# A change to a kernel

A Trainium2 kernel in raw Bass. Each change is traced through the code before it is run; then its result is given, and at the end why.

## The inputs

From the reference program:

~~~python
D_MODEL = 1024
BATCH = 1
SEQ = 256
DEPTH = 2
A_HEADS = 16
A_KV_HEADS = 4
A_HEAD_DIM = 64
A_REP = A_HEADS // A_KV_HEADS
IDX_HEADS = 8
IDX_DIM = 64
IDX_TOPK_MAX = 256
Q_BLOCK = 128
A_Q = A_HEADS * A_HEAD_DIM
A_KV = A_KV_HEADS * A_HEAD_DIM
A_IN = A_Q + 2 * A_KV + IDX_HEADS * IDX_DIM + IDX_DIM + IDX_HEADS
A_SPLITS = (A_Q, A_Q + A_KV, A_Q + 2 * A_KV, A_Q + 2 * A_KV + IDX_HEADS * IDX_DIM,
            A_Q + 2 * A_KV + IDX_HEADS * IDX_DIM + IDX_DIM)
B_HEADS = 4
B_DK = D_MODEL // 2 // B_HEADS
B_DV = D_MODEL // B_HEADS
B_GATE_RANK = 16
B_GATE_TAU = 16.0
B_CHUNK = 64
B_QK = B_HEADS * B_DK
B_V = B_HEADS * B_DV
B_IN = 2 * B_QK + 2 * B_V + B_GATE_RANK
B_SPLITS = (B_QK, 2 * B_QK, 2 * B_QK + B_V, 2 * B_QK + 2 * B_V)
D_FF = 4 * D_MODEL
ROPE_THETA = 500000.0
ROT_DIM = A_HEAD_DIM // 4
LN_EPS = 1e-5
RMS_EPS = 1e-6
DN_ALPHA = (2 * DEPTH) ** 0.25
DN_BETA = (8 * DEPTH) ** -0.25
N_A_LAYERS = (DEPTH + 1) // 2
N_B_LAYERS = DEPTH // 2
N_MIXERS = 2
def setup_inputs(seed=0):
    out = dict(first_inputs(seed))
    for name, value in second_inputs(seed + 1).items():
        if name != "x":
            out[name + "_2"] = value
    return out
def setup_inputs(seed=0):
    import zlib
    import numpy as np
    out = dict(_drawn_inputs(seed))
    spreads = {}
    factors = {'b_b_a': 7.078,
     'b_g_norm': 8.0,
     'mla_q_norm_2': 8.0,
     'mla_kv_norm_2': 8.0,
     'hgrn_lb_logits_2': 8.0,
     'hgrn_out_norm_2': 5.923}
    for name, (base, spread) in spreads.items():
        noise = np.random.default_rng([zlib.crc32(name.encode()), seed]).standard_normal(out[name].shape)
        drawn = base * np.exp(spread * noise) if base else spread * noise
        out[name] = __import__('jax').numpy.asarray(drawn.astype(out[name].dtype))
    for name, factor in factors.items():
        out[name] = (out[name] * factor).astype(out[name].dtype)
    return out
~~~

## The kernel

This version passes the check below. Parts that the changes do not touch are left out, as marked.

~~~python
from contextlib import ExitStack
import numpy as np
import concourse.bass as bass
from concourse import mybir
from concourse.alu_op_type import AluOpType as ALU
F32 = mybir.dt.float32
F32R = mybir.dt.float32r
I32 = mybir.dt.int32
ACT = mybir.ActivationFunctionType
AX_X = mybir.AxisListType.X
P = 128
SEQ = 256
TT = SEQ // P
D = 1024
KD = D // P
DEPTH = 2
ALPHA = float((2 * DEPTH) ** 0.25)
# ... lines 18 to 32 left out
M_SCALE = float((M_NOPE + M_ROPE) ** -0.5)
RING = 5
# ... lines 35 to 37 left out
FG = 256
MLP_GROUPS = DFF // FG
FFN_GROUPS = DFF2 // FG
# ... lines 41 to 46 left out
PI_B = float(np.float32(np.round((TWO_PI - PI_A) * 2.0**21) / 2.0**21))
PI_C = float(np.float32(TWO_PI - PI_A - PI_B))
PI_MAX = 3.1415925
RSQRT_SEED_8 = float(0x5F3759DF - (3 << 23) - (1 << 31))
V_BA, V_QN, V_KVN, V_LB, V_ROWS = 0, 4, 6, 8, 24
LEVELS = [128, 64, 32, 16, 8, 4, 2, 1]
def inverse_frequencies():
    a = [float(np.float32(500000.0) ** np.float32(-i / 16.0)) for i in range(0, 16, 2)]
    m = [float(np.float32(10000.0) ** np.float32(-i / 64.0)) for i in range(0, 64, 2)]
    return a, m
def build(nc, t, out):
    with ExitStack() as ctx:
# ... lines 59 to 101 left out
        def bank(b, n=512):
            return ps[:, b, 0:n]
# ... lines 104 to 107 left out
        first = {}
# ... lines 109 to 117 left out
        def column_chunks(name, w, c0, count):
            for q in range(count):
                chunk(name, rows_of(w, 0, KD, c0 + FG * q, FG), KD, FG)
# ... lines 121 to 124 left out
        chunk("dsa_k", rows_of(a_in, 0, KD, A_K, FG), KD, FG)
        square_chunks("dsa_q", a_in, A_Q)
        chunk("dsa_v", rows_of(a_in, 0, KD, A_V, FG), KD, FG)
        square_chunks("dsa_o", t["a_w_o"][0])
        def mlp_chunks(layer):
            up, down = t["mlp_w_up"][layer], t["mlp_w_down"][layer]
            for q in range(MLP_GROUPS):
                chunk(f"up{layer}.{q}", rows_of(up, 0, KD, FG * q, FG), KD, FG)
# ... lines 133 to 136 left out
        def ffn_chunks(layer):
            w_in, down = t["ffn_w_in_2"][layer], t["ffn_w_down_2"][layer]
            for q in range(FFN_GROUPS):
                chunk(f"g{layer}.{q}", rows_of(w_in, 0, KD, FG * q, FG), KD, FG)
                chunk(f"u{layer}.{q}", rows_of(w_in, 0, KD, DFF2 + FG * q, FG), KD, FG)
# ... lines 142 to 151 left out
        column_chunks("gla_k", b_in, 512, 2)
# ... lines 153 to 167 left out
        for w in range(2):
            column_chunks(f"hgrn_f{w}", t["hgrn_w_in_2"][0], 1024 + 512 * w, 2)
            column_chunks(f"hgrn_q{w}", t["hgrn_w_in_2"][0], 512 * w, 2)
# ... lines 171 to 182 left out
        def _(sp):
            for tt in range(TT):
                sp.dma_start(x[:, tt, :], t["x"][0, tt * P : (tt + 1) * P, :]).then_inc(s[f"x_landed{tt}"], 16)
            for n in range(N_CHUNKS):
# ... lines 187 to 189 left out
                dst = raw[:, n % RING, 0 : k * cols].rearrange("p (k c) -> p k c", k=k)
                sp.dma_start(dst, src).then_inc(s[f"raw_landed{n % RING}"], 16)
# ... lines 192 to 228 left out
        q4 = [half(0, 0).rearrange("p (h n) -> p h n", h=4), half(0, 1).rearrange("p (h n) -> p h n", h=4)]
        k4 = [half(1, 0).rearrange("p (h n) -> p h n", h=4), half(1, 1).rearrange("p (h n) -> p h n", h=4)]
        g4 = [half(2, 0).rearrange("p (h n) -> p h n", h=4), half(2, 1).rearrange("p (h n) -> p h n", h=4)]
# ... lines 232 to 248 left out
        def block_decays(w, m):
            if m == 1:
                return g4[w].rearrange("p h n -> p (h n)")
# ... lines 252 to 260 left out
        def _(pool):
# ... lines 262 to 339 left out
            g.tensor_scalar(ikw[:, :, A_HD:A_SMALL], ikw[:, :, A_HD:A_SMALL], float(IDX_HEADS**-0.5), None, ALU.mult).then_inc(s["index_rotated"], 1)
# ... lines 341 to 423 left out
        def _(pe):
# ... lines 425 to 429 left out
            def weights(n, k, cols):
                slot = n % RING
                return [w[:, slot, 0 : k * cols].rearrange("p (k c) -> p k c", k=k) for w in (whi, wlo)]
            def take(n):
                pe.wait_ge(s["lo_done"], n + 1)
            def rows(n, k, cols, k0, total_k, outs, src=(xh, xl), operand=None):
                w = weights(n, k, cols)
# ... lines 437 to 446 left out
            def by_rows(n, k, cols, k0, total_k, outs, src=(xh, xl)):
                take(n)
# ... lines 449 to 463 left out
            def to_norm(j, downs, slots, ready):
                def part(q, tt, c):
                    w = weights(downs[q], 2, D)
# ... lines 467 to 471 left out
                for q in range(len(downs)):
                    pe.wait_ge(s["h_lo"], ready[q])
                    take(downs[q])
# ... lines 475 to 483 left out
            def by_tile(j, src, n0, done, half, j_next, side=None):
# ... lines 485 to 490 left out
                for q in range(4):
                    take(n0 + q)
# ... lines 493 to 507 left out
            def rows_chunk(j, n, tt, o, at=None, within=None):
                w = weights(n, KD, FG)
# ... lines 510 to 524 left out
            def first_two(j, n):
                b = ROWS_AT[j]
                out = lambda i, tt: ps[:, i + 2 * tt, 0:256]
                take(n)
                rows_chunk(j, n, 0, out(0, 0)).then_inc(s["rows_done"], 1)
                take(n + 1)
# ... lines 531 to 533 left out
            def columns(w, o, f0=0, f1=2):
                for f in range(f0, f1):
                    for kk in range(KD):
                        last = three(o[:, 256 * f : 256 * f + 256], [v[:, kk, P * f : P * f + P] for v in w],
                                     [v[:, kk, :] for v in (xh, xl)], kk == 0, kk == KD - 1)
                return last
            def side_by_side(n, b):
                take(n)
                w = weights(n, KD, FG)
                for f in range(2):
                    for kk in range(KD):
                        mm(bank(b + f), w[0][:, kk, P * f : P * f + P], xhl[:, kk, :, :].rearrange("p a n -> p (a n)"), start=(kk == 0), stop=False)
                    for kk in range(KD):
                        last = mm(bank(b + f, 256), w[1][:, kk, P * f : P * f + P], xh[:, kk, :], start=False, stop=(kk == KD - 1))
                last.then_inc(s["w_done"], 1)
            def turn_to_columns(j, n, o):
                for tt in range(TT):
                    turn_tile(j, x, tt)
                take(n)
                w = weights(n, KD, FG)
# ... lines 554 to 559 left out
                columns(w, o, 1).then_inc(s["w_done"], 1)
# ... lines 561 to 571 left out
            def down(n, slot, start):
                w = weights(n, 2, D)
# ... lines 574 to 578 left out
            def mlp(layer):
# ... lines 580 to 583 left out
                def hidden(g):
# ... lines 585 to 588 left out
                    side_by_side(up(g), 6 - 2 * (g % 2))
                for g in range(MLP_GROUPS - HOLD):
                    hidden(g + 2)
                    pe.wait_ge(s["h_lo"], hcount(layer, 0, g) + 1)
                    take(dn(g))
# ... lines 594 to 597 left out
            def ffn(layer):
# ... lines 599 to 606 left out
                def hidden(g):
                    if g >= 2:
                        pe.wait_ge(s["gate_summed"], (FFN_GROUPS - 1) * layer + g - 1)
                    side_by_side(gn_(g), 6)
# ... lines 611 to 614 left out
                    side_by_side(un(g), 4)
                for g in range(FFN_GROUPS - HOLD):
                    hidden(g + 1)
                    pe.wait_ge(s["h_lo"], hcount(layer, 1, g) + 1)
                    take(dn(g))
# ... lines 620 to 669 left out
            def decay_steps(c, steps):
                w = int(c == 2)
                F = decayed[w].rearrange("p (h n) -> p h n", h=4)
                for n_step in steps:
                    pe.wait_ge(s[f"operands{c}"], max(n_step, 1))
                    if n_step >= 2 or (n_step == 1 and c > 0):
                        pe.wait_ge(s[f"picked{c}"], max(n_step - 1, 1))
                    b0 = step_bank(c, n_step)
                    for h in range(4):
                        if n_step == 8:
                            last = mm(ps[:, b0, P * h : P * h + P], k4[w][:, h, 0:P], F[:, h, P:SEQ], start=True, stop=True)
                            continue
                        for tt in range(TT):
                            keys = k4[w][:, h, P * tt : P * tt + P]
                            if n_step == 0:
                                o = ps[:, b0 + h // 2, 256 * (h % 2) + P * tt : 256 * (h % 2) + P * tt + P]
                                last = mm(o, keys, q4[w][:, h, P * tt : P * tt + P], start=True, stop=True)
                            else:
                                m = LEVELS[8 - n_step]
                                o = ps[:, b0, 64 * (2 * h + tt) : 64 * (2 * h + tt) + 64].rearrange("p (b n) -> p b n", n=m)
                                last = mm(o, keys, F[:, h, P * tt : P * tt + P].rearrange("p (b e n) -> p b e n", e=2, n=m)[:, :, 1, :],
                                          start=True, stop=True)
                    last.then_inc(s[f"step_done{c}"], 1)
# ... lines 693 to 707 left out
            def ple(layer, j):
                n0 = first[f"ple{layer}"]
                parts = [v[:, P_SLOT, :].rearrange("p (k n) -> p k n", k=2) for v in (hh, hl)]
                take(n0)
# ... lines 712 to 723 left out
            take(n)
            w = weights(n, KD, A_SMALL)
# ... lines 726 to 731 left out
            take(n)
            rows(n, KD, FG, 0, KD, [(0, slice(0, FG), bank(4, FG))])
# ... lines 734 to 737 left out
            rows(n, KD, FG, 0, KD, [(1, slice(0, FG), bank(5, FG))]).then_inc(s["w_done"], 1)
# ... lines 739 to 766 left out
            by_rows(first["dsa_v"], KD, FG, 0, KD, [(tt, slice(0, FG), bank(6 + tt, FG)) for tt in range(TT)])
            def turn_queries(tt):
                pe.wait_ge(s["q_rotated"], tt + 1)
                for hf in range(2):
                    if tt == 0:
                        pe.wait_ge(s["kT_done"], hf + 1)
                    else:
                        pe.wait_ge(s["v_act" if hf == 0 else "v_dve"], 1)
                    for q in range(4):
                        last = nc.tensor.transpose(ps[:, 4 + 2 * tt + hf, P * q : P * q + P], qtok[:, tt, P * (4 * hf + q) : P * (4 * hf + q) + P], ident[:, :])
                    last.then_inc(s["q_turned"], 1)
                pe.wait_ge(s["qT_done"], 2 * tt + 2)
            turn_queries(0)
            def dsa_scores(o, b, h, n):
                return mm(o, qT[:, h // 2, b * P : b * P + P], kT[:, h // 4, h % 2, 0:n], start=True, stop=True)
            attention(ATT_UNITS, dsa_scores, lambda kt, h: kvi[:, kt, 256 + 64 * (h // 4) : 320 + 64 * (h // 4)], A_HD,
                      lambda: turn_queries(1))
            by_tile(T_DSA, y, first["dsa_o"], "acc_done", "half_done", T_X1)
            mlp(0)
            first_two(T_X2, first["gla_q"])
            n = first["gla_low"]
            take(n)
            w = weights(n, KD, B_RANK)
            for part, (w_part, x_part) in enumerate(((0, 0), (1, 0), (0, 1))):
                for kk in range(KD):
                    last = mm(ps[0:B_RANK, 0, 0:SEQ], w[w_part][:, kk, :], (xh, xl)[x_part][:, kk, :],
                              start=(part == 0 and kk == 0), stop=(part == 2 and kk == KD - 1))
            last.then_inc(s["w_done"], 1)
            turn_rows(ROWS_AT[T_X2], 1)
            pe.wait_ge(s["lowT_done"], 1)
            pe.wait_ge(s["wa2_landed"], 16)
            for h in range(4):
                last = mm(ps[:, 6 + h // 2, 256 * (h % 2) : 256 * (h % 2) + 256], wa2[:, P * h : P * h + P], alowT[:, :], start=True, stop=True)
# ... lines 800 to 808 stand in the diff
            pe.wait_ge(s["v_out"], 4)
            for q in range(4):
                square(first["gla_r"], 0, q, q + 1)
                decay_steps(0, GLA_STEPS[q + 4])
            pe.wait_ge(s["r_out"], 4)
            decay_values([0], 256)
            by_tile(T_GLA, y, first["gla_o"], "acc_done", "half_done", T_X3)
            mlp(1)
            for tt in range(TT):
                if tt == 1:
                    turn_tile(T_X4, x, 1)
                for q in range(2):
                    n = first["mla_down"] + q
                    take(n)
                    last = rows(n, 4, 512, 4 * q, KD, [(tt, slice(0, 512), bank(tt))], operand=(T_X4, tt))
                    if tt == 1:
                        last.then_inc(s["w_done"], 1)
                if tt == 0:
                    last.then_inc(s["first_latents"], 1)
            def turn_latents(tt):
                pe.wait_ge(s["lat_done"], tt + 1)
                for q in range(4):
                    last = nc.tensor.transpose(ps[:, 4 + tt, P * q : P * q + P], latn[:, tt, P * q : P * q + P], ident[:, :])
                last.then_inc(s["lat_turned"], 1)
            turn_latents(0)
            n = first["mla_down"] + 2
            take(n)
            rows(n, KD, M_ROPE, 0, KD, [(0, slice(0, M_ROPE), bank(2, M_ROPE))])
            w = weights(n, KD, M_ROPE)
            for part, (x_part, w_part) in enumerate(((xh, 0), (xh, 1), (xl, 0))):
                for kk in range(KD):
# ... lines 840 to 892 left out
            for c in range(2):
                n = first["mla_q"] + c
                take(n)
                w = [v.rearrange("p k (h d) -> p k h d", h=4) for v in weights(n, 2, 768)]
# ... lines 897 to 900 left out
            take(n)
            w = [v.rearrange("p k (h d) -> p k h d", h=4) for v in weights(n, 2, D)]
# ... lines 903 to 912 left out
            pe.wait_ge(s["kn_out"], 2)
            pe.wait_ge(s["krT_done"], 1)
            pe.wait_ge(s["qrT_done"], 1)
            logits(0)
            turn_query_parts(1)
            pe.wait_ge(s["vM_out"], 2)
            logits(1)
            n = first["mla_kv"] + 1
            take(n)
            w = [v.rearrange("p k (h d) -> p k h d", h=4) for v in weights(n, 2, D)]
            pe.wait_ge(s["qrT_done"], 2)
            heads_columns(w, 4, 2).then_inc(s["kn_done"], 1)
            heads_rows(w, 6, 2, 2 * P).then_inc(s["w_done"], 1)
            turn_probs(0)
            pe.wait_ge(s["m_read"], 1)
            pe.wait_ge(s["kn_out"], 4)
            logits(2)
            turn_probs(1)
            pe.wait_ge(s["m_read"], 2)
            logits(3)
            pe.wait_ge(s["vM_out"], 4)
            values(0)
            values(1)
            turn_probs(2)
            values(2)
            pe.wait_ge(s["m_read"], 4)
            turn_probs(3)
            turn_tile(T_MLA, y, 0)
            values(3)
            by_tile(T_MLA, y, first["mla_o"], "acc_done", "half_done", T_X5)
# ... lines 943 to 964 stand in the diff
                    decay_steps(c, HGRN_STEPS[q][c])
            pe.wait_ge(s["v_out"], 8)
            for q in range(4):
                square(first["hgrn_gate"], 0, q, q + 1)
                for c in (1, 2):
                    decay_steps(c, HGRN_STEPS[q + 4][c])
            pe.wait_ge(s["r_out"], 8)
            decay_values([1, 2], P)
            by_tile(T_HGRN, y, first["hgrn_o"], "acc_done", "half_done", T_X8)
            ffn(1)
            ple(1, T_X9)
        @block.scalar
        def _(act):
            n_step = [0]
            n_hi = [0]
            a = nc.scalar
            def step(ins):
                ins.then_inc(s["act_step"], 1)
                n_step[0] += 1
                act.wait_ge(s["act_step"], n_step[0])
            def hi_part(n):
                slot, w = n % RING, width[n]
                act.wait_ge(s[f"raw_landed{slot}"], 16 * (n // RING + 1))
                if n >= RING:
                    act.wait_ge(s["w_done"], n - RING + 1)
                a.activation(whi[:, slot, 0:w], raw[:, slot, 0:w], ACT.Copy).then_inc(s["hi_done"], 1)
            def ahead(n):
                while n_hi[0] <= min(n + LEAD, N_CHUNKS - 1):
                    hi_part(n_hi[0])
                    n_hi[0] += 1
            def until(n):
                ahead(n - LEAD)
            def turned_tile(j, tt):
                for hf in range(2):
                    u = 2 * tt + hf
                    act.wait_ge(s["turned"], 4 * j + u + 1)
                    a.activation(xh[:, 4 * hf : 4 * hf + 4, P * tt : P * tt + P],
                                 bank(4 + u).rearrange("p (k n) -> p k n", k=4), ACT.Copy).then_inc(s["turn_hi"], 1)
# ... lines 1003 to 1012 left out
            def rows_copy(j, n_last, i, tt):
# ... lines 1014 to 1017 left out
                a.activation(staged[:, i, tt, :], ps[:, i + 2 * tt, 0:256], ACT.Copy).then_inc(s["rows_out"], 1)
# ... lines 1019 to 1031 left out
            def mlp(layer):
                up = lambda g: first[f"up{layer}.{g}"]
                j = (T_X1, T_X3)[layer]
                for g in range(MLP_GROUPS):
# ... lines 1036 to 1042 left out
                    else:
                        ahead(up(g))
                        act.wait_ge(s["h_full"], MLP_GROUPS * layer + g + 1)
                        a.activation(hh[:, slot, :], buf[2][:, 512 * slot : 512 * slot + 512], ACT.Copy).then_inc(s["h_hi"], 1)
# ... lines 1047 to 1052 left out
            def ffn(layer):
                gn_, un = (lambda g, c=c: first[f"{c}{layer}.{g}"] for c in "gu")
                j = (T_X5, T_X8)[layer]
                for g in range(FFN_GROUPS):
# ... lines 1057 to 1064 left out
                    a.activation(sig, bank(4) if g == 0 else sig, ACT.Silu).then_inc(s["h_act"], 1)
                    if g == 0:
                        rows_copy(j, gn_(0) - 1, 1, 1)
                        act.wait_ge(s["p_turned"], layer + 1)
                        a.activation(hh[:, P_SLOT, :], bank(0), ACT.Copy).then_inc(s["p_hi"], 1)
# ... lines 1070 to 1072 left out
                    a.activation(hh[:, g % 3, :], prod, ACT.Copy).then_inc(s["h_hi"], 1)
# ... lines 1074 to 1079 left out
            def attention(units):
# ... lines 1081 to 1089 left out
                def copies(u):
                    act.wait_ge(s["probs_turned"], u + 1)
                    a.activation(probT[:, u % 2, 0:512], bank(probs_bank(u)), ACT.Copy).then_inc(s["probT_act"], 1)
# ... lines 1093 to 1110 left out
            def ple(layer, j):
# ... lines 1112 to 1114 left out
                for u in range(4):
# ... lines 1116 to 1121 left out
                    a.activation(side[:, u // 2, 512 * (u % 2) : 512 * (u % 2) + 512], bank(4 + u), ACT.Copy).then_inc(s["side_out"], 1)
# ... lines 1123 to 1126 left out
                for u in range(4):
# ... lines 1128 to 1133 left out
                    a.activation(y[:, u // 2, 512 * (u % 2) : 512 * (u % 2) + 512], bank(u), ACT.Sigmoid).then_inc(s["sig_done"], 1)
            turned(T_X0)
            until(first["dsa_iq"] + 1)
            for w, (sn, cs) in enumerate(((sinA, cosA), (sinM, cosM))):
                act.wait_ge(s["angle_done"], w + 1)
                a.activation(sn[:, :, :], cs[:, :, :], ACT.Sin)
                a.activation(cs[:, :, :], cs[:, :, :], ACT.Sin, scale=0.5).then_inc(s["sines_done"], 1)
# ... lines 1141 to 1143 left out
            a.activation(kvi[:, 0, 512:1024], bank(2), ACT.Copy).then_inc(s["iq_act"], 1)
            act.wait_ge(s["w_done"], first["dsa_small"] + 1)
            a.activation(smallT[:, :], ps[0:A_SMALL, 0, 0:SEQ], ACT.Copy).then_inc(s["small_copied"], 1)
# ... lines 1147 to 1149 left out
            a.activation(ikw[:, :, :], bank(1, TT * A_SMALL).rearrange("p (t c) -> p t c", t=TT), ACT.Copy).then_inc(s["small_out"], 1)
            until(first["dsa_q"] + 1)
            act.wait_ge(s["w_done"], first["dsa_k"] + 1)
            a.activation(kvi[:, 0, 0:FG], bank(4, FG), ACT.Copy).then_inc(s["k_act"], 1)
            for tt in range(TT):
                act.wait_ge(s["index_turned"], tt + 1)
                a.activation(iqT[:, :, P * tt : P * tt + P], bank(6 + tt).rearrange("p (k n) -> p k n", k=4), ACT.Copy).then_inc(s["indexT_done"], 1)
                for e in range(2):
                    r = slice(64 * e, 64 * e + 64)
                    last = a.activation(ikT[r, e, P * tt : P * tt + P], ps[r, 4 + tt, 0:P], ACT.Copy)
                last.then_inc(s["indexT_done"], 1)
            until(first["dsa_q"] + 2)
            for u, (b, hs) in enumerate(INDEX_UNITS):
                act.wait_ge(s["index_scores"], u + 1)
                if u >= 4:
                    act.wait_ge(s["index_added"], u - 3)
                a.activation(relu_s[:, u % 4, :], bank(4 + u % 4), ACT.Relu, scale=float(A_HD**-0.5)).then_inc(s["index_relu"], 1)
            until(first["dsa_q"] + 3)
            for tt in range(TT):
                act.wait_ge(s["k_turned"], tt + 1)
                for e in range(2):
                    r = slice(64 * e, 64 * e + 64)
                    last = a.activation(kT[r, :, e, P * tt : P * tt + P], ps[r, 4 + tt, :].rearrange("p (k n) -> p k n", k=4), ACT.Copy)
                last.then_inc(s["kT_done"], 1)
            until(first["dsa_v"])
            a.activation(warm[:, 0:1], inv[:, 0:1], ACT.Exp)
            act.wait_ge(s["w_done"], first["dsa_q"] + 4)
            for u in range(4):
                a.activation(qtok[:, u // 2, 512 * (u % 2) : 512 * (u % 2) + 512], bank(u), ACT.Copy).then_inc(s["q_out"], 1)
            until(first["dsa_o"])
            act.wait_ge(s["w_done"], first["dsa_v"] + 1)
            a.activation(kvi[:, 0, FG : 2 * FG], bank(6, FG), ACT.Copy).then_inc(s["v_act"], 1)
            for u in range(4):
                tt, hf = u // 2, u % 2
                act.wait_ge(s["q_turned"], u + 1)
                a.activation(qT[:, 4 * hf : 4 * hf + 4, P * tt : P * tt + P], bank(4 + u).rearrange("p (k n) -> p k n", k=4),
                             ACT.Copy).then_inc(s["qT_done"], 1)
            attention(ATT_UNITS)
            turned_tile(T_DSA, 0)
            ahead(first["dsa_o"] + 1)
            turned_tile(T_DSA, 1)
            normed(0, first["dsa_o"] + 3, T_X1)
# ... lines 1192 to 1199 stand in the diff
            act.wait_ge(s["w_done"], first["gla_low"] + 1)
            a.activation(alowT[:, :], ps[0:B_RANK, 0, 0:SEQ], ACT.Copy).then_inc(s["lowT_done"], 1)
            act.wait_ge(s["rows_turned"], 2 * ROWS_AT[T_X2] + 2)
            projected(1)
            ahead(first["gla_q"] + 1)
            act.wait_ge(s["gates"], 1)
            for h in range(4):
                last = a.activation(expo[0][:, 256 * h : 256 * h + 256], ps[:, 6 + h // 2, 256 * (h % 2) : 256 * (h % 2) + 256],
                                    ACT.Identity, bias=vcol[:, V_BA + h : V_BA + h + 1])
            step(last)
            step(a.activation(expo[1], expo[0], ACT.Abs))
            ahead(first["gla_low"])
# ... lines 1212 to 1219 stand in the diff
            act.wait_ge(s["gate_logs"], 2)
            a.activation(expo[0][:, 0:1008], expo[0][:, 0:1008], ACT.Exp, scale=1.0 / 16.0).then_inc(s["gate_exps"], 1)
            for q in range(4):
                ahead(first["gla_v"] + q)
            act.wait_ge(s["w_done"], first["gla_v"] + 4)
            for u in range(4):
                a.activation(vtok[:, u // 2, 512 * (u % 2) : 512 * (u % 2) + 512], bank(u), ACT.Copy).then_inc(s["v_out"], 1)
            for q in range(4):
                ahead(first["gla_r"] + q)
            act.wait_ge(s["w_done"], first["gla_r"] + 4)
            for u in range(4):
                a.activation(gate[:, u // 2, 512 * (u % 2) : 512 * (u % 2) + 512], bank(u), ACT.Silu).then_inc(s["r_out"], 1)
            ahead(first["gla_o"])
            decay_squares([0], 256)
            turned_tile(T_GLA, 0)
            ahead(first["gla_o"] + 1)
            turned_tile(T_GLA, 1)
            normed(2, first["gla_o"] + 3, T_X3)
            mlp(1)
            normed(3, first["mla_down"] - 1, T_X4)
            ahead(first["mla_down"] - 1)
            def latent_squares(tt):
                for w in range(2):
                    last = a.activation(rot4[:, 2 * tt + w, :], ps[:, tt, 256 * w : 256 * w + 256], ACT.Square, accum_out=ss[:, tt, w : w + 1])
                last.then_inc(s["lat_squares"], 1)
            def latent_hi(tt):
                act.wait_ge(s["latT_full"], tt + 1)
                a.activation(latT[:, 0, :, P * tt : P * tt + P], lat[:, tt, :].rearrange("p (k n) -> p k n", k=4), ACT.Copy).then_inc(s["latT_hi"], 1)
            def two_banks(dst, c, b0, signal):
                for u in range(2):
                    a.activation(dst[:, 4 * c + 2 * u : 4 * c + 2 * u + 2, :].rearrange("p h n -> p (h n)"), bank(b0 + u), ACT.Copy).then_inc(s[signal], 1)
            def query_parts(c):
                act.wait_ge(s["qr_turned"], c + 1)
                a.activation(qrT[:, 2 * c : 2 * c + 2, :].rearrange("p c (t n) -> p t c n", t=TT), bank(4 + c).rearrange("p (t c n) -> p t c n", t=TT, c=2),
                             ACT.Copy).then_inc(s["qrT_done"], 1)
# ... lines 1255 to 1262 left out
            def first_probs(u):
                act.wait_ge(s["m_turned"], u + 1)
                a.activation(probT[:, u % 2, 0:512], bank((1, 4, 1, 2)[u]), ACT.Copy).then_inc(s["m_probT_act"], 1)
# ... lines 1266 to 1275 left out
            for tt in range(TT):
                a.activation(krtok[:, tt, :], bank(2 + tt, M_ROPE), ACT.Copy).then_inc(s["kr_out"], 1)
# ... lines 1278 to 1282 left out
                ahead(first["mla_q"] + 1 + c)
            act.wait_ge(s["kn_done"], 1)
            two_banks(knT, 0, 0, "kn_out")
            act.wait_ge(s["kr_turned"], 1)
            for e in range(2):
                r = slice(64 * e, 64 * e + 64)
                last = a.activation(krT[r, e, :], ps[r, 6, 0:SEQ], ACT.Copy)
            last.then_inc(s["krT_done"], 1)
            query_parts(0)
            ahead(first["mla_kv"] + 1)
            query_parts(1)
            exps(0)
            ahead(first["mla_o"])
            act.wait_ge(s["kn_done"], 2)
            two_banks(knT, 1, 4, "kn_out")
            exps(1)
            first_probs(1)
            exps(2)
            exps(3)
            first_probs(3)
            turned_tile(T_MLA, 0)
            ahead(first["mla_o"] + 1)
            turned_tile(T_MLA, 1)
            normed(4, first["mla_o"] + 3, T_X5)
            ffn(0)
            ple(0, T_X6)
            turned_tile(T_X7, 0)
            ahead(first["hgrn_f0"] - 2)
            turned_tile(T_X7, 1)
            ahead(first["hgrn_f0"] - 1)
            for w in range(2):
# ... lines 1314 to 1328 stand in the diff
            for u in range(4):
                a.activation(vtok[:, u // 2, 512 * (u % 2) : 512 * (u % 2) + 512], bank(u), ACT.Copy).then_inc(s["v_out"], 1)
            for q in range(4):
                ahead(first["hgrn_gate"] + q)
            act.wait_ge(s["w_done"], first["hgrn_gate"] + 4)
            for u in range(4):
                a.activation(gate[:, u // 2, 512 * (u % 2) : 512 * (u % 2) + 512], bank(u), ACT.Silu).then_inc(s["r_out"], 1)
            ahead(first["hgrn_o"])
            decay_squares([1, 2], P)
            turned_tile(T_HGRN, 0)
            ahead(first["hgrn_o"] + 1)
            turned_tile(T_HGRN, 1)
            normed(6, first["hgrn_o"] + 3, T_X8)
            ffn(1)
            ple(1, T_X9)
        @block.vector
        def _(dve):
            n_step = [0]
            n_lo = [0]
            v = nc.vector
            def step(ins):
                ins.then_inc(s["dve_step"], 1)
                n_step[0] += 1
                dve.wait_ge(s["dve_step"], n_step[0])
            def lo_part(n):
                slot, w = n % RING, width[n]
                dve.wait_ge(s["hi_done"], n + 1)
                v.tensor_tensor(wlo[:, slot, 0:w], raw[:, slot, 0:w], whi[:, slot, 0:w].bitcast(F32), ALU.subtract).then_inc(s["lo_done"], 1)
            def ahead(n):
                while n_lo[0] <= min(n + LEAD, N_CHUNKS - 1):
                    lo_part(n_lo[0])
                    n_lo[0] += 1
# ... lines 1361 to 1426 left out
            def sum_parts(n, b, dst):
                dve.wait_ge(s["w_done"], n + 1)
                return v.tensor_reduce(dst.rearrange("p (f n) -> p f n", f=2), ps[:, b : b + 2, :].rearrange("p f (a n) -> p f n a", a=2), AX_X, ALU.add)
            def mlp(layer):
                up = lambda g: first[f"up{layer}.{g}"]
                for g in range(MLP_GROUPS):
# ... lines 1433 to 1438 left out
                    else:
                        ahead(up(g))
                        sum_parts(up(g), 6 - 2 * (g % 2), r).then_inc(s["up_summed"], 1)
# ... lines 1442 to 1450 left out
            def ffn(layer):
                gn_, un = (lambda g, c=c: first[f"{c}{layer}.{g}"] for c in "gu")
                for g in range(FFN_GROUPS):
# ... lines 1454 to 1456 left out
                    if g > 0:
                        ahead(gn_(g))
                        sum_parts(gn_(g), 6, sig).then_inc(s["gate_summed"], 1)
                        ahead(un(g))
                        sum_parts(un(g), 4, prod).then_inc(s["side_summed"], 1)
# ... lines 1462 to 1478 left out
            def attention(units, bias_of, scale, heads):
                n_units = len(units)
                hd = D // heads
                def prepare(u):
# ... lines 1483 to 1488 left out
                    dst = logit[:, u % 2, 0 : 4 * n].rearrange("p (h n) -> p h n", h=4)
                    bb = bias_of(b)[:, 0:n].unsqueeze(1).broadcast_to([P, 4, n])
                    v.scalar_tensor_tensor(dst, src, scale, bb, ALU.mult, ALU.add).then_inc(s["logit_read"], 1)
                    dve.wait_ge(s["logit_read"], u + 1)
                    v.tensor_reduce(negmax[:, u % 2, :], dst, AX_X, ALU.max, negate=True).then_inc(s["negmax"], 1)
# ... lines 1494 to 1521 left out
            def tree(w, op):
                for m in (2, 4, 8, 16, 32, 64):
                    pair = (expo[1] if w == 0 and m == 2 and op == ALU.add else block_decays(w, m // 2)).rearrange("p (b e) -> p b e", e=2)
                    last = v.tensor_tensor(block_decays(w, m), pair[:, :, 0], pair[:, :, 1], op)
# ... lines 1526 to 1528 left out
            def advance(c, n_step):
                w, m = int(c == 2), LEVELS[8 - n_step]
                dve.wait_ge(s[f"step_done{c}"], n_step + 1)
                K, F, decays = k4[w].rearrange("p h n -> p (h n)"), decayed[w], block_decays(w, m)
                if m < 64:
                    nb = 512 // m
                    keys, queries = (ap.rearrange("p (b e n) -> p b e n", e=2, n=m) for ap in (K, F))
                    by = decays.rearrange("p (b e) -> p b e", e=2)
                    moved = ((keys[:, :, 0, :], by[:, :, 1:2].broadcast_to([P, nb, m])), (queries[:, :, 1, :], by[:, :, 0:1].broadcast_to([P, nb, m])))
                else:
                    keys, queries = (ap.rearrange("p (h t e n) -> p h t e n", t=TT, e=2, n=m) for ap in (K, F))
                    by = decays.rearrange("p (h t e) -> p h t e", t=TT, e=2)
                    moved = ((keys[:, :, 0, 0, :], by[:, :, 0, 1:2].broadcast_to([P, 4, m])), (queries[:, :, 1, 1, :], by[:, :, 1, 0:1].broadcast_to([P, 4, m])))
# ... lines 1542 to 1544 left out
            def pick(c, n_step):
# ... lines 1546 to 1561 left out
                queries = own.rearrange("p h t (b e n) -> p (h t) b e n", e=2, n=m)[:, :, :, 1, :]
                mk = masks[:, 7 - n_step, :].rearrange("p (b e n) -> p b e n", e=2, n=m)[:, :, 1, :].bitcast(I32)
                src = ps[:, b0, :].rearrange("p (g b n) -> p g b n", g=8, n=m)
                v.copy_predicated(queries, mk.unsqueeze(1).broadcast_to([P, 8, P // (2 * m), m]), src).then_inc(s[f"picked{c}"], 1)
            def decay_steps(c, steps):
                for n_step in steps:
                    if 1 <= n_step < 8:
                        advance(c, n_step)
                    pick(c, n_step)
# ... lines 1571 to 1646 left out
            v.tensor_copy(kvi[:, 1, 0:FG], bank(5, FG)).then_inc(s["k_dve"], 1)
# ... lines 1648 to 1658 left out
                        ins = v.tensor_scalar(score[:, b, 0:n], rs, w, None, ALU.mult)
                    else:
                        ins = v.scalar_tensor_tensor(score[:, b, 0:n], rs, w, score[:, b, 0:n], ALU.mult, ALU.add)
                    if i == len(hs) - 1:
                        ins.then_inc(s["index_added"], 1)
                        dve.wait_ge(s["index_added"], u + 1)
                    else:
                        step(ins)
            until(first["dsa_q"] + 3)
            dve.wait_ge(s["score_masked"], TT)
            for r in range(TOPK // 8):
                if r == TOPK // 16:
                    until(first["dsa_v"])
                for b in range(TT):
                    ins = v.max(top8[:, b, :], work[:, b, r % 2, :])
                step(ins)
                for b in range(TT):
                    ins = v.match_replace(work[:, b, 1 - r % 2, :], top8[:, b, :], work[:, b, r % 2, :], TAKEN)
                step(ins)
            for b in range(TT):
                v.tensor_scalar(work[:, b, 1, :], work[:, b, 0, :], 1.05 * NOT_CAUSAL, MASKED, ALU.is_gt, ALU.mult).then_inc(s["chosen"], 1)
            dve.wait_ge(s["w_done"], first["dsa_v"] + 1)
            v.tensor_copy(kvi[:, 1, FG : 2 * FG], bank(7, FG)).then_inc(s["v_dve"], 1)
            dve.wait_ge(s["bias_done"], TT)
            attention(ATT_UNITS, lambda b: bias[:, b, :], float(A_HD**-0.5), A_HEADS)
            layer_norm(0, first["dsa_o"] + 3, T_X1)
            mlp(0)
            layer_norm(1, first["gla_q"] - 1, T_X2)
            ahead(first["gla_low"])
            dve.wait_ge(s["tail_done"], 1)
            v.scalar_tensor_tensor(expo[1], expo[0], 0.0, expo[1], ALU.min, ALU.subtract).then_inc(s["gate_logs"], 1)
# ... lines 1690 to 1699 stand in the diff
            for q in range(4):
                ahead(first["gla_v"] + q)
                decay_steps(0, GLA_STEPS[q])
            for q in range(4):
                ahead(first["gla_r"] + q)
                decay_steps(0, GLA_STEPS[q + 4])
            gated(4, 64)
            ahead(first["gla_o"])
            decay_output([0], 256, T_GLA)
            ahead(first["gla_o"] + 1)
            layer_norm(2, first["gla_o"] + 3, T_X3)
            mlp(1)
            layer_norm(3, first["mla_down"] - 1, T_X4)
            def latent_scale(tt):
                c0 = 16 * tt
                vals = [small[:, c0 + 2 * q : c0 + 2 * q + 2] for q in range(4)]
                r, tmp = small[:, c0 + 8 : c0 + 10], small[:, c0 + 10 : c0 + 12]
                dve.wait_ge(s["lat_squares"], tt + 1)
                for q, factor in enumerate((64.0, 16.0, 4.0, 1.0)):
                    last = v.tensor_scalar(vals[q], ss[:, tt, 0:2], factor / 256.0, factor * RMS_EPS, ALU.mult, ALU.add)
                step(last)
                step(v.tensor_scalar(r.bitcast(I32), vals[3].bitcast(I32), 1, None, ALU.logical_shift_right))
                step(v.tensor_scalar(r.bitcast(I32), r.bitcast(I32), -1.0, RSQRT_SEED_8, ALU.mult, ALU.add))
                for m in range(3):
                    for w in range(2):
                        last = v.scalar_tensor_tensor(tmp[:, w : w + 1], r[:, w : w + 1], vals[m][:, w : w + 1], r[:, w : w + 1], ALU.mult, ALU.mult)
                    step(last)
                    step(v.scalar_tensor_tensor(r, tmp, -3.0, r, ALU.add, ALU.mult))
                for w in range(2):
                    last = v.tensor_scalar(latn[:, tt, 256 * w : 256 * w + 256], ps[:, tt, 256 * w : 256 * w + 256], r[:, w : w + 1], None, ALU.mult)
# ... lines 1730 to 1739 left out
            def prepare(u):
# ... lines 1741 to 1746 left out
                dst = logit[:, u % 2, 0 : 4 * n].rearrange("p (h n) -> p h n", h=4)
                v.scalar_tensor_tensor(dst, src, M_SCALE, causal[:, b, 0:n].unsqueeze(1).broadcast_to([P, 4, n]), ALU.mult, ALU.add).then_inc(s["m_read"], 1)
                dve.wait_ge(s["m_read"], u + 1)
                v.tensor_reduce(negmax[:, u % 2, :], dst, AX_X, ALU.max, negate=True).then_inc(s["m_negmax"], 1)
# ... lines 1751 to 1780 left out
            prepare(0)
            ahead(first["mla_kv"])
            prepare(1)
            ahead(first["mla_kv"] + 1)
            ahead(first["mla_o"])
            kv_copies(1)
            probs(0)
            prepare(2)
            probs(1)
            prepare(3)
            output(0)
            probs(2)
            output(1)
            output(2)
            probs(3)
            turned(T_MLA, 0)
            output(3)
            turned(T_MLA, 1)
            ahead(first["mla_o"] + 1)
            layer_norm(4, first["mla_o"] + 3, T_X5)
            ffn(0)
            layer_norm(5, first["ple0"] - 1, T_X6)
            ple(0, T_X6)
            output_operand(T_X7)
            ahead(first["hgrn_f0"] - 1)
            def gates(w):
                dve.wait_ge(s["f_out"], 2 * w + 2)
                for h in range(4):
                    hc = slice(4 * w + h, 4 * w + h + 1)
                    v.tensor_scalar(k4[w][:, h, :], k4[w][:, h, :], one[:, hc], None, ALU.mult)
                    last = v.tensor_scalar(g4[w][:, h, :], g4[w][:, h, :], one[:, hc], e1[:, hc], ALU.mult, ALU.add)
# ... lines 1812 to 1833 stand in the diff
                ahead(first["hgrn_v"] + q)
                for c in (1, 2):
                    decay_steps(c, HGRN_STEPS[q][c])
            for q in range(4):
                ahead(first["hgrn_gate"] + q)
                for c in (1, 2):
                    decay_steps(c, HGRN_STEPS[q + 4][c])
            gated(8, 80)
            ahead(first["hgrn_o"])
            decay_output([1, 2], P, T_HGRN)
            ahead(first["hgrn_o"] + 1)
            layer_norm(6, first["hgrn_o"] + 3, T_X8)
            ffn(1)
            layer_norm(7, first["ple1"] - 1, T_X9)
            ple(1, T_X9)
INDEX_UNITS = [(0, [0, 1, 2, 3]), (0, [4, 5, 6, 7])] + [(1, [2 * i, 2 * i + 1]) for i in range(4)]
GLA_STEPS = [[0, 1], [2], [3], [4], [5], [6], [7], [8]]
HGRN_EARLY = [[0, 1], [2], [3]]
HGRN_STEPS = [{1: [4], 2: [0, 1]},
              {1: [5], 2: [2]},
              {1: [6], 2: [3]},
              {1: [7], 2: [4]},
              {1: [8], 2: [5]},
              {1: [], 2: [6]},
              {1: [], 2: [7]},
              {1: [], 2: [8]}]
ATT_UNITS = [(b, g) for g in range(A_HEADS // 4) for b in range(TT)]
MLA_UNITS = [(b, g) for g in range(M_HEADS // 4) for b in range(TT)]
def hcount(layer, kind, group):
    return (MLP_GROUPS * layer if kind == 0 else 2 * MLP_GROUPS + FFN_GROUPS * layer) + group
def sums(layer, group):
# ... lines 1865 to 1889 left out
~~~

## The check

Each version is built for the chip and then run in the instruction-level simulator with its race detector on. The run must end, and the outputs must be finite and agree with the reference within bounds. A version can fail by a data race, a semaphore race, a deadlock, NaN or inf, wrong values, a read of memory that it has not written, or a refusal by the build. The simulator fills memory that was never written with NaN and refuses most reads of bytes that still belong to an earlier tile.

## Change 1, to the kernel above

~~~diff
--- before.py
+++ after.py
@@ -800,9 +800,9 @@
             last.then_inc(s["gates"], 1)
             for q in range(2):
                 n = first["gla_k"] + q
-                take(n)
                 pe.wait_ge(s["qk_out"], q + 1)
-                columns(weights(n, KD, FG), bank(4 + q)).then_inc(s["w_done"], 1)
+                side_by_side(n, 2 * q)
+            pe.wait_ge(s["keys_summed"], 2)
             for q in range(4):
                 square(first["gla_v"], 0, q, q + 1)
                 decay_steps(0, GLA_STEPS[q])
@@ -943,22 +943,21 @@
             ffn(0)
             ple(0, T_X6)
             turn_to_columns(T_X7, first["hgrn_f0"], bank(0))
-            def half_columns(name, b, q):
-                n = first[name] + q
-                take(n)
-                columns(weights(n, KD, FG), bank(b + q)).then_inc(s["w_done"], 1)
-            half_columns("hgrn_f0", 0, 1)
+            def half_columns(name, q, summed):
+                if summed:
+                    pe.wait_ge(s["half_summed"], summed)
+                side_by_side(first[name] + q, 2 * q)
+            half_columns("hgrn_f0", 1, 0)
+            pe.wait_ge(s["f_out"], 1)
+            half_columns("hgrn_q0", 0, 0)
+            half_columns("hgrn_q0", 1, 1)
             for q in range(2):
-                half_columns("hgrn_q0", 4, q)
+                half_columns("hgrn_f1", q, 2 + q)
+            decay_steps(1, HGRN_EARLY[0])
             for q in range(2):
-                half_columns("hgrn_f1", 2, q)
-            decay_steps(1, HGRN_EARLY[0])
-            pe.wait_ge(s["f_out"], 2)
-            for q in range(2):
-                half_columns("hgrn_q1", 0, q)
+                half_columns("hgrn_q1", q, 4 + q)
                 decay_steps(1, HGRN_EARLY[1 + q])
-            pe.wait_ge(s["f_out"], 4)
-            pe.wait_ge(s["qk_out"], 8)
+            pe.wait_ge(s["half_summed"], 7)
             for q in range(4):
                 square(first["hgrn_v"], 0, q, q + 1)
                 for c in (1, 2):
@@ -1192,8 +1191,8 @@
             mlp(0)
             normed(1, first["gla_q"] - 1, T_X2)
             def projected(q):
-                dst = (q4[0] if q < 2 else k4[0])[:, 2 * (q % 2) : 2 * (q % 2) + 2, :].rearrange("p h n -> p (h n)")
-                a.activation(dst, bank(4 + q % 2), ACT.Copy, scale=float(P**-0.5) if q < 2 else 1.0).then_inc(s["qk_out"], 1)
+                dst = q4[0][:, 2 * q : 2 * q + 2, :].rearrange("p h n -> p (h n)")
+                a.activation(dst, bank(4 + q), ACT.Copy, scale=float(P**-0.5)).then_inc(s["qk_out"], 1)
             act.wait_ge(s["rows_turned"], 2 * ROWS_AT[T_X2] + 1)
             projected(0)
             rows_copy(T_X2, first["gla_q"] - 1, 1, 1)
@@ -1212,8 +1211,6 @@
             step(a.activation(expo[1], expo[1], ACT.Exp, scale=-1.0))
             a.activation(expo[1], expo[1], ACT.Ln, bias=1.0).then_inc(s["tail_done"], 1)
             for q in range(2):
-                act.wait_ge(s["w_done"], first["gla_k"] + q + 1)
-                projected(2 + q)
                 ahead(first["gla_k"] + q)
             act.wait_ge(s["gate_logs"], 1)
             a.activation(block_decays(0, 1), expo[1], ACT.Exp, scale=1.0 / 16.0).then_inc(s["gate_exps"], 1)
@@ -1314,15 +1311,22 @@
                 for q in range(2):
                     n = first[f"hgrn_f{w}"] + q
                     ahead(n)
-                    act.wait_ge(s["w_done"], n + 1)
                     pair = lambda ap: ap[:, 2 * q : 2 * q + 2, :].rearrange("p h n -> p (h n)")
-                    a.activation(pair(k4[w]), bank(2 * w + q), ACT.Sigmoid, scale=-1.0)
-                    a.activation(pair(g4[w]), bank(2 * w + q), ACT.Sigmoid).then_inc(s["f_out"], 1)
+                    if (w, q) == (0, 0):
+                        act.wait_ge(s["w_done"], n + 1)
+                        forget = bank(0)
+                    else:
+                        act.wait_ge(s["half_summed"], 3 * w + q)
+                        forget = pair(g4[w])
+                    a.activation(pair(k4[w]), forget, ACT.Sigmoid, scale=-1.0).then_inc(s["k_sig"], 1)
+                    act.wait_ge(s["k_sig"], 2 * w + q + 1)
+                    a.activation(pair(g4[w]), forget, ACT.Sigmoid).then_inc(s["f_out"], 1)
                 for q in range(2):
                     ahead(first[f"hgrn_q{w}"] + q)
-                act.wait_ge(s["w_done"], first[f"hgrn_q{w}"] + 2)
                 for q in range(2):
-                    a.activation(q4[w][:, 2 * q : 2 * q + 2, :].rearrange("p h n -> p (h n)"), bank((4, 0)[w] + q), ACT.Silu).then_inc(s["qk_out"], 1)
+                    act.wait_ge(s["half_summed"], 4 * w + q + 2)
+                    queries = q4[w][:, 2 * q : 2 * q + 2, :].rearrange("p h n -> p (h n)")
+                    a.activation(queries, queries, ACT.Silu).then_inc(s["qk_out"], 1)
             for q in range(4):
                 ahead(first["hgrn_v"] + q)
             act.wait_ge(s["w_done"], first["hgrn_v"] + 4)
@@ -1690,10 +1694,12 @@
             dve.wait_ge(s["gate_logs"], 1)
             v_logs = tree(0, ALU.add)
             v_logs.then_inc(s["gate_logs"], 1)
-            ahead(first["gla_k"] + 1)
+            for q in range(2):
+                ahead(first["gla_k"] + q)
+                sum_parts(first["gla_k"] + q, 2 * q, k4[0][:, 2 * q : 2 * q + 2, :].rearrange("p h n -> p (h n)")).then_inc(s["keys_summed"], 1)
             dve.wait_ge(s["masks_done"], 1)
             dve.wait_ge(s["att_zeroed"], 1)
-            dve.wait_ge(s["qk_out"], 4)
+            dve.wait_ge(s["qk_out"], 2)
             dve.wait_ge(s["gate_exps"], 1)
             v.tensor_tensor(decayed[0], q4[0].rearrange("p h n -> p (h n)"), block_decays(0, 1), ALU.mult).then_inc(s["operands0"], 1)
             dve.wait_ge(s["gate_exps"], 2)
@@ -1812,22 +1818,26 @@
                 step(last)
                 step(tree(w, ALU.mult))
             def decayed_queries(w):
-                dve.wait_ge(s["qk_out"], 6 + 2 * w)
+                dve.wait_ge(s["qk_out"], 4 + 2 * w)
                 v.tensor_tensor(decayed[w], q4[w].rearrange("p h n -> p (h n)"), block_decays(w, 1), ALU.mult).then_inc(s[f"operands{w + 1}"], 1)
-            for q in range(2):
-                ahead(first["hgrn_f0"] + q)
+            def summed_half(name, q, dst):
+                n = first[name] + q
+                ahead(n)
+                sum_parts(n, 2 * q, dst[:, 2 * q : 2 * q + 2, :].rearrange("p h n -> p (h n)")).then_inc(s["half_summed"], 1)
+            ahead(first["hgrn_f0"])
+            summed_half("hgrn_f0", 1, g4[0])
+            summed_half("hgrn_q0", 0, q4[0])
             gates(0)
-            for q in range(2):
-                ahead(first["hgrn_q0"] + q)
+            summed_half("hgrn_q0", 1, q4[0])
             dve.wait_ge(s["att_zeroed"], 2)
             decayed_queries(0)
             for q in range(2):
-                ahead(first["hgrn_f1"] + q)
+                summed_half("hgrn_f1", q, g4[1])
             decay_steps(1, HGRN_EARLY[0])
+            summed_half("hgrn_q1", 0, q4[1])
             gates(1)
-            ahead(first["hgrn_q1"])
             decay_steps(1, HGRN_EARLY[1])
-            ahead(first["hgrn_q1"] + 1)
+            summed_half("hgrn_q1", 1, q4[1])
             decay_steps(1, HGRN_EARLY[2])
             decayed_queries(1)
             for q in range(4):
~~~

### Trace

1. Hunks in order.
- PE GLA keys: `columns` into banks 4/5 becomes `side_by_side(n, 2 * q)` into banks 0,1 and 2,3, plus a wait on `keys_summed`.
- PE HGRN: `half_columns` now uses `side_by_side` into banks 2q and 2q+1, gated by `half_summed`. The late `f_out` and `qk_out` waits go.
- ACT `projected`: queries only, banks 4 and 5.
- ACT GLA: the key copies and their `w_done` waits go.
- ACT HGRN: the sigmoids read bank 0 once and otherwise `g4` in place. `k_sig` is new. Silu runs in place on `q4`.
- DVE GLA: `sum_parts` into `k4[0]`, and the `qk_out` wait goes from 4 to 2.
- DVE HGRN: `summed_half` writes `g4`/`q4` and increments `half_summed`. `decayed_queries` waits for 4 + 2w.

2. Shapes of the sum. `side_by_side` fills `bank(b + f)` with 512 columns: 0:256 hold both weight parts against `xh`, and 256:512 hold the high weight against `xl`. `sum_parts` reads `ps[:, b : b + 2, :]` as `p f (a n)` with a=2, reduces over a, and writes [128, 2, 256]. The destination `k4[0][:, 2q:2q+2, :]` is 2 heads × 256 columns, the same layout that `columns` gave. It is a single PSUM input on the Vector engine with an fp32 SBUF output, which is legal. Shapes agree.

3. GLA banks. Do banks 0 to 3 still hold something unread when the keys are written? Bank 0 held the low-rank product, and PE has passed `pe.wait_ge(s["lowT_done"], 1)`. Banks 0 to 3 also held `first_two`'s rows, which are copied to `staged` before `turn_rows` can transpose them. `turn_rows` is issued earlier on PE; its inner waits are left out. After the keys, `pe.wait_ge(s["keys_summed"], 2)` stands before `square(first["gla_v"], ...)`. That covers the DVE reads of banks 0 to 3.

4. GLA counts and progress. `qk_out` gets two increments in GLA. PE waits for 1 and 2, DVE for 2. DVE's `sum_parts(gla_k)` needs PE's first key product, which needs `qk_out` 1 from `projected(0)`, far earlier on ACT, and `lo_done`, which `ahead` has served. ACT's `ahead(gla_k + q)` no longer follows a `w_done` wait for that chunk. `hi_part(n)` waits for n − 4, and `mlp` already calls `ahead(up(g))` before the result of `up(g)` is awaited, so the pattern makes progress for the same `LEAD` (its value is left out). No cycle shows. PE reads `k4[0]` in step 0 behind `keys_summed` 2.

5. New names `keys_summed`, `half_summed`, `k_sig`. The construction of `s` is in lines left out, so nothing is concluded from it.

6. HGRN on DVE, the value of `half_summed` after each sum:
- `summed_half("hgrn_f0", 1, g4[0])`: 1
- `summed_half("hgrn_q0", 0, q4[0])`: 2
- after `gates(0)`, `summed_half("hgrn_q0", 1, q4[0])`: 3
- `hgrn_f1`, q=0 into `g4[1]`: 4; q=1: 5
- `hgrn_q1`, q=0 into `q4[1]`: 6; q=1: 7.

7. PE against that table. f0 half 1 goes to banks 2,3. Then `f_out` 1 frees bank 0, and q0 half 0 goes to 0,1. q0 half 1 waits for 1 (banks 2,3 summed). f1 half 0 waits for 2 (0,1 summed) and half 1 for 3. q1 halves wait for 4 and 5. The last wait, 7, stands before `hgrn_v`. Each bank pair is reused only after its sum, so the PE side holds.

8. ACT against the table, w=0. (0,0): `w_done`, bank 0. (0,1): `3 * w + q` = 1, f0 half 1 is in `g4[0]`: right. `k_sig` 2 orders the read of `forget` by the first sigmoid before the in-place second. Queries: `4 * w + q + 2` gives 2 and 3, matching q0. `qk_out` reaches 4, which `decayed_queries(0)` awaits.

9. ACT with w=1. Queries: 4 + 0 + 2 = 6 and 7, matching q1. For the forget halves, `act.wait_ge(s["half_summed"], 3 * w + q)` gives 3 for q=0 and 4 for q=1. The table needs 4 and 5. At 3 only q0 half 1 has been summed, and `g4[1]` heads 0,1 have not been written by `hgrn_f1`. Does something else order it?

10. The candidates. The ACT `w_done` wait of the old code is now only in the (0,0) branch. `ahead(hgrn_f1 + q)` leads to `hi_part` waits of n − 4 on `w_done`; for the chunk at n + LEAD this says at most that chunks before f1 + q are consumed, and says nothing of the DVE sums of f1. The preceding Silu waited for 3 only. `k_sig` is ACT's own. On the DVE side, the f1 sum waits for `w_done` of f1, and `decayed_queries(0)` before it waits for `qk_out` 4, which ACT issues just before its w=1 trip. So DVE gets past `decayed_queries(0)` only after ACT's second Silu, while ACT moves straight on to read `g4[1]`.

11. The consequence. ACT's `a.activation(pair(k4[1]), forget, ACT.Sigmoid, scale=-1.0)` reads `g4[1]` heads 0,1 while DVE's `sum_parts(f1, 0, g4[1]...)` writes those bytes, with no semaphore between them. ACT's in-place sigmoid also writes them. For q=1 the wait for 4 shows f1 half 0 summed, not half 1, so heads 2,3 have the same hole. The engines run independently with only semaphores between them, as the Trainium skill's architecture overview states. A read and a write, and two writes, are unordered. ACT will probably read the stale bytes too, and DVE's later sum would overwrite the sigmoid, but the missing order is there on any timing.

12. The remaining places. `gates(1)` waits for `f_out` 4 after q1 half 0 is summed; ACT reaches 4 without needing q1, so there is no cycle. The `qk_out` wait of 6 matches 2 + 4. PE reads `k4[1]` and `q4[1]` only behind `operands2`.

13. Weighing. The GLA half and the HGRN bank rotation trace cleanly. The forget wait for w=1 is one short on both halves, so ACT and DVE touch `g4[1]` unordered. Stale contents would also give wrong values or NaN later, but the race is met first and does not depend on the schedule. The forecast is a data race on `g4[1]`.

Verdict before the run: it fails with a data race (chance of passing: 3 in 100).

### Result

The version failed with a data race.

~~~text
RaceCondition: Single-core race (core 0)
WRITE(buf2) without proper synchronization with prior op READ(buf2) which is Activation instruction #453, but this WRITE is only synchronized with Activation instructions through #452.
Prior Instruction I-9208 : ACT Activation wait:S[half_summed]>=3 out=[dt.float32@buf1_set+1024:[[2048, 128], [1, 512]]] in=[dt.float32@buf2_set+1024:[[2048, 128], [1, 512]], 0, -1, 0] func=ActivationFunctionType.Sigmoid  update:S[k_sig]++1
Current Instruction I-10920 : DVE TensorReduce wait:S[w_done]>=150 out=[dt.float32@buf2_set+1024:[[2048, 128], [1, 512]]] in=[dt.float32@ps_set:[[4096, 128], [512, 2], [1, 256], [256, 2]]] op=AluOpType.add axis=AxisListType.X  update:S[half_summed]++1
~~~

## Trying a fix

Step 9 of the trace found this fault. I-9208 is the `w = 1`, `q = 0` sigmoid, waiting for `half_summed` 3; I-10920 is the f1 sum. The repair must give thresholds 1, 4 and 5, which `4 * w + q` supplies for both `w = 1` halves.

~~~diff
--- before.py
+++ after.py
@@ -1317,5 +1317,5 @@
                         forget = bank(0)
                     else:
-                        act.wait_ge(s["half_summed"], 3 * w + q)
+                        act.wait_ge(s["half_summed"], 4 * w + q)
                         forget = pair(g4[w])
                     a.activation(pair(k4[w]), forget, ACT.Sigmoid, scale=-1.0).then_inc(s["k_sig"], 1)
~~~

Each forget sigmoid for w = 1 now follows its own sum, and w = 0 keeps its wait for 1. The higher counts add no cycle: both f1 sums stand on DVE before `gates(1)` waits for `f_out` 4, and neither needs those sigmoids. The remaining risk is a second fault behind this one, in the reuse of `q4[1]` or in left-out lines such as `step_bank`; the printed counts 6 and 7 agree. Chance of passing: 88 in 100.

The patched version passed the check.

The run confirms that the patched wait cures the fault, in the simulator only; the patched version was not run on a chip. The waits reach no further than each half's own sum. The forecast's "neither needs those sigmoids" is false: the second f1 sum needs `hi_part` from ACT's `ahead(n)`, issued after the first half's sigmoids. No cycle results, since those wait for 4. Left-out `step_bank` was named only as a risk.

## Why change 1 failed

The Trainium skill's architecture overview gives the rule: engines run in parallel and only semaphores order them. Before the change, ACT read the PSUM bank behind its own `w_done` wait and wrote `g4` itself, so no DVE sum wrote there. A chip would be harmed too (not run): ACT would likely read old contents, and the later sum would overwrite the sigmoid.

The trace in hindsight. Step 9 decided it, and steps 6 and 8 hold beside it. Step 10 named an edge of the right kind, DVE ordered after the second Silu, but missed a later one: ACT's `ahead(n)` issues a weight copy before the first sigmoid on `g4[1]`, which DVE awaits through `hi_done` in `lo_part`. So "ACT moves straight on to read `g4[1]`" is not exact, but that copy does not order the sigmoid and the conclusion stands.

Besides steps 3 to 5, which say so themselves, at least two steps rest on left-out lines. Step 10's "at most that chunks before f1 + q are consumed" depends on `LEAD`. Step 7's "the PE side holds" takes no account of `step_bank`; the pass of the patched version supports it in the simulator only. That pass also answers step 5's doubt over the new semaphore names. Step 13's stale values or NaN were not run.

To carry over. When one semaphore counts several writes of one engine in program order, tabulate the count after each increment and compare every wait formula with it for each loop index, not only the first pass.
